# A change to a kernel

A Trainium2 kernel in raw Bass. Each change is traced through the code before it is run; then its result is given, and at the end why.

## The inputs

From the reference program:

~~~python
D_MODEL = 1024
BATCH = 1
SEQ = 256
DEPTH = 2
GRID_W = 64
CTX_LEN = 256
EPS = 1e-6
CONV_DIM = 512
CONV_K = 31
MLSTM_HEADS = 4
MLSTM_DIM = 1024
MLSTM_HEAD_DIM = MLSTM_DIM // MLSTM_HEADS
MLSTM_CHUNK = 64
M_INIT = -1e30
ATTN_HEADS = 8
ATTN_KV_HEADS = 2
ATTN_GROUP = ATTN_HEADS // ATTN_KV_HEADS
ATTN_HEAD_DIM = 64
ATTN_DIM = ATTN_HEADS * ATTN_HEAD_DIM
KV_DIM = ATTN_KV_HEADS * ATTN_HEAD_DIM
Q_BLOCK = 128
ROPE_THETA = 10000.0
D_FF = 2816
FFN_CONV_K = 3
N_BRANCH = 3
IN_SIZES = (2 * CONV_DIM, 3 * MLSTM_DIM, MLSTM_DIM, 4 * MLSTM_HEADS, ATTN_DIM, KV_DIM, KV_DIM, N_BRANCH * D_MODEL)
N_IN = sum(IN_SIZES)
HEAD_DIM = 64
ROT_DIM = HEAD_DIM // 4
ROPE_THETA_2 = 500000.0
DIFF_HEADS = 4
DIFF_VDIM = 2 * HEAD_DIM
SB_HEADS = 8
MOBA_HEADS = 8
MOBA_BLOCK = 256
MOBA_TOPK = 3
MOBA_Q_CHUNK = 64
FFN_DIM = 2816
NORM_EPS = 1e-6
DIFF_QK_W = DIFF_HEADS * 2 * HEAD_DIM
DIFF_W = DIFF_HEADS * DIFF_VDIM
SB_W = SB_HEADS * HEAD_DIM
MOBA_W = MOBA_HEADS * HEAD_DIM
def setup_inputs(seed=0):
    out = dict(first_inputs(seed))
    for name, value in second_inputs(seed + 1).items():
        if name != "x":
            out[name + "_2"] = value
    return out
def setup_inputs(seed=0):
    import zlib
    import numpy as np
    out = dict(_drawn_inputs(seed))
    spreads = {}
    factors = {'norm1_w': 4.37,
     'norm2_w': 4.007,
     'branch_gate_b': 8.0,
     'conv_dw_b': 3.169,
     'conv_ln_w': 6.954,
     'conv_ln_b': 5.573,
     'mlstm_norm_w': 8.0,
     'q_norm_w': 8.0,
     'k_norm_w': 8.0,
     'ffn_conv_b': 3.202,
     'diff_norm_g_2': 16.924,
     'g_ffn1_pre_2': 11.202,
     'g_ffn1_post_2': 22.498,
     'g_mix_post_2': 12.475,
     'g_ffn2_pre_2': 15.287,
     'g_ffn2_post_2': 30.911,
     'lam_q1_2': 2.833,
     'g_mix_pre_2': 3.004}
    for name, (base, spread) in spreads.items():
        noise = np.random.default_rng([zlib.crc32(name.encode()), seed]).standard_normal(out[name].shape)
        drawn = base * np.exp(spread * noise) if base else spread * noise
        out[name] = jnp.asarray(drawn.astype(out[name].dtype))
    for name, factor in factors.items():
        out[name] = (out[name] * factor).astype(out[name].dtype)
    return out
~~~

## The kernel

This version passes the check below. Parts that the changes do not touch are left out, as marked.

~~~python
from contextlib import ExitStack
import numpy as np
import concourse.bass as bass
from concourse import mybir
F32 = mybir.dt.float32
ACT = mybir.ActivationFunctionType
ALU = mybir.AluOpType
AX = mybir.AxisListType
P = 128
D = 1024
KD = D // P
SEQ = 256
CTX = 256
NT = CTX + SEQ
X0 = CTX
# ... lines 16 to 26 left out
FF = 2816
FK = FF // P
# ... lines 29 to 49 left out
BANKS = 8
SUM_RING = 3
# ... lines 52 to 72 left out
    at, out = 0, {}
# ... lines 74 to 138 left out
        self.bank, self.n, self.per = bank, n, per
class Block:
    def __init__(self, slot, n, per, cols):
        self.slot, self.n, self.per, self.cols, self.after = slot, n, per, cols, None
# ... lines 143 to 145 left out
class Pair:
    def __init__(self, units, h, first):
        self.units, self.h, self.wide = units, h, h == 2 * P
        self.order = [1, 5, 2, 6, 3, 7, 4] if first else [1, 2, 7, 6, 5, 3, 4]
        if self.wide:
            two_six, one_seven, three_four, five = units
            self.at = {1: (one_seven, 0), 7: (one_seven, 1), 2: (two_six, 0), 6: (two_six, 1),
                       3: (three_four, 0), 4: (three_four, 1), 5: (five, 0)}
# ... lines 154 to 159 stand in the diff
    def unit(self, p):
        return self.at[p][0]
    def columns(self, p, n=1):
        a = self.at[p][1] * self.h
        return slice(a, a + n * self.h)
class Plan:
    def __init__(self):
        self.bank_uses, self.slot_uses = [0] * BANKS, [0] * RING
        self.bank_at = self.slot_at = 0
        self.units, self.blocks, self.weights, self.pairs, self.n_chunks = {}, {}, [], {}, 0
        self.per_bank, self.per_slot = [0] * BANKS, [0] * RING
    def take_units(self, name, n):
        out = []
        for _ in range(n):
            b = self.bank_at % BANKS
            out.append(Unit(b, self.bank_uses[b], self.per_bank))
            self.bank_uses[b] += 1
            self.bank_at += 1
        self.units.setdefault(name, []).extend(out)
        return out
# ... lines 180 to 185 stand in the diff
            self.take_blocks(name, "v2" if name == "sv2" else "gt2", 1, SLOT, first)
        self.take_at(name, 6 + g % 2)
        self.blocks[name][-1].after = self.units[name][-1]
# ... lines 189 to 199 left out
        units, blocks = self.take_units(name, n_units), self.take_blocks(name, dram, n_blocks, cols, first)
        for b, block in enumerate(blocks):
            block.after = units[((b + 1) * n_units + n_blocks - 1) // n_blocks - 1]
# ... lines 203 to 208 stand in the diff
    def pair(self, name, h, leads=True):
        units = self.take_units(name, 4 if h == 2 * P else 2)
        pairs = self.pairs.setdefault(name, [])
        pairs.append(Pair(units, h, leads and not pairs))
        return units
    def pair_in(self, name, h, j, leads=False):
        units = self.pair(name, h, leads)
# ... lines 216 to 238 left out
        units = self.pair(name, h, True)
        block.after = units[2] if h == 2 * P else units[1]
# ... lines 241 to 260 left out
    plan = Plan()
# ... lines 262 to 336 left out
        units, blocks = plan.take_units(f"pj{l}", KD), plan.take_blocks(f"pj{l}", f"pj{l}", 2, SLOT)
# ... lines 338 to 366 left out
    plan.before2 = (list(plan.bank_uses), list(plan.slot_uses))
    plan.bank_at += -plan.bank_at % BANKS
    plan.slot_at += -plan.slot_at % RING
    plan.per_bank, plan.per_slot = [0] * BANKS, [0] * RING
# ... lines 371 to 405 left out
        plan.per_bank[b] = plan.bank_uses[b] - plan.before2[0][b]
    for s in range(RING):
        plan.per_slot[s] = plan.slot_uses[s] - plan.before2[1][s]
    plan.weights1, plan.weights2 = plan.weights[:n_weights], plan.weights[n_weights:]
# ... lines 410 to 441 left out
    at, out = 0, []
# ... lines 443 to 446 left out
class Tally:
    def __init__(self):
        self.made, self.taken = {}, {}
    def sent(self, sem, n=1):
        self.made[sem.name] = self.made.get(sem.name, 0) + n
        return self.made[sem.name]
    def at(self, sem, n):
        return n
    def next(self, sem, n=1):
        self.taken[sem.name] = self.taken.get(sem.name, 0) + n
        return self.taken[sem.name]
def build(nc, dram, out, plan, weights):
    ctx = ExitStack()
    with ctx:
        def sb(name, cols):
            return ctx.enter_context(nc.sbuf_tensor(name, [P, cols], F32))
        def sem(name):
            return ctx.enter_context(nc.semaphore(name))
# ... lines 465 to 473 left out
        res, hn = cut(res_t, 0, KD, NT), cut(h_t, 0, KD, NT)
# ... lines 475 to 480 left out
        wsum = cut(mixer_t, 0, SUM_RING, 3, NT)
# ... lines 482 to 484 left out
        at = iter(range(0, 480))
# ... lines 486 to 499 left out
        mark = little(1)
# ... lines 501 to 503 left out
        ident, ones, bd = cst("ident", P), cst("ones", P), cst("bd", P)
        eps, one = cst("eps"), cst("one")
# ... lines 506 to 530 left out
        merged2, yb = cut(osig_t, 0, KD, SEQ), cut(osig_t, 2048, KD, SEQ)
# ... lines 532 to 569 left out
        hnorm2, sq2, rope_t = cut(turned_t, 0, KD, SEQ), cut(turned_t, 2048, KD, SEQ), cut(turned_t, 2048, 2, SEQ)
        swapped = [cut(region_b, 0, KD, SEQ), cut(region_b, 5120, KD, SEQ)]
        dsq = cut(region_b, 4864, 2, 2, SEQ)
        bank = [ctx.enter_context(nc.psum_tensor(f"bank{b}", [P, 512], F32)) for b in range(BANKS)]
        conditions_landed, inputs_landed = sem("conditions_landed"), sem("inputs_landed")
        parameters_landed, constants_landed = sem("parameters_landed"), sem("constants_landed")
        slot_landed = [sem(f"slot{s}_landed") for s in range(RING)]
        bank_full = [sem(f"bank{b}_full") for b in range(BANKS)]
        bank_free = [sem(f"bank{b}_free") for b in range(BANKS)]
        out_stored = sem("out_stored")
        act_step, dve_step = sem("act_step"), sem("dve_step")
        cc_cleared, silu_c, mod_ready, res_ready, sq_ready, post_sq = (sem(n) for n in (
            "cc_cleared", "silu_c", "mod_ready", "res_ready", "sq_ready", "post_sq"))
        sum_ready, rstd_ready, scaled, h_ready, h2_ready, gate_abs = (sem(n) for n in (
            "sum_ready", "rstd_ready", "scaled", "h_ready", "h2_ready", "gate_abs"))
        gate_ln, gate_am, v_room, warg_ready, w_exp, pw_ready = (sem(n) for n in (
            "gate_ln", "gate_am", "v_room", "warg_ready", "w_exp", "pw_ready"))
        hr_ready, hnorm_ready, asq_ready, ars_ready, ars_used, aqn_ready = (sem(n) for n in (
            "hr_ready", "hnorm_ready", "asq_ready", "ars_ready", "ars_used", "aqn_ready"))
        aqk_ready, amax_ready, aexp_ready, anorm_ready, zarg_ready, apt_ready = (sem(n) for n in (
            "aqk_ready", "amax_ready", "aexp_ready", "anorm_ready", "zarg_ready", "apt_ready"))
        conv_done, lnx_ready, lsq_ready, lnr_ready, lnz_ready = (sem(n) for n in (
            "conv_done", "lnx_ready", "lsq_ready", "lnr_ready", "lnz_ready"))
        conv_h, merged_ready, cv_mid, silu_ready, hid_ready, lam_prod = (sem(n) for n in (
            "conv_h", "merged_ready", "cv_mid", "silu_ready", "hid_ready", "lam_prod"))
        rope_ready, ob_ready = (sem(n) for n in (
            "rope_ready", "ob_ready"))
        sums_made, sums_used, one_copied, hid2_ready, turned_ready, mix_step, chunk_done = (sem(n) for n in (
            "sums_made", "sums_used", "one_copied", "hid2_ready", "turned_ready", "mix_step", "chunk_done"))
        gains_ready = sem("gains_ready")
        qk_pair, swap_landed = sem("qk_pair"), [sem(f"swap{i}_landed") for i in range(2)]
        pre_sq, pre_sum, mix_scaled, hnorm2_ready = sem("pre_sq"), sem("pre_sum"), sem("mix_scaled"), sem("hnorm2_ready")
        isums_made, isums_used, conv_gated, osig_ready, aq_copied = (sem(n) for n in (
# ... lines 603 to 608 stand in the diff
            per_layer = use.per[use.bank if isinstance(use, Unit) else use.slot]
            n = use.n
            if i.__class__ is not int or i:
# ... lines 612 to 615 left out
        def emptied(eng, u, l=0):
            eng.wait_ge(bank_free[u.bank], count(u, 0, l) + 1)
# ... lines 618 to 635 left out
        def _(sp):
            inputs = [(con[:, 0:NCON_FIRST], dram["con"][:, 0:NCON_FIRST]), (res[:, :, 0:CTX], dram["ctx"]),
                      (res[:, :, X0:NT], dram["x"])]
            def wait_done(b, i=0, i_step=0, l=0):
# ... lines 640 to 643 left out
                else:
                    sp.wait_ge(bank_full[b.after.bank], count(b.after, i, l, i_step) + 1)
# ... lines 646 to 713 left out
        def _(pe):
            T = Tally()
            def begin(u, i=0, l=0, step=1):
                n = count(u, i, l, step)
                if n.__class__ is not int or n > 0:
                    pe.wait_ge(bank_free[u.bank], n)
# ... lines 720 to 730 left out
            def gemm(name, src, c0, c1, l=0, ready=None, after=None):
                units, blocks = plan.units[name], plan.blocks[name]
                n_full = len(blocks) // RING
                def body(i, first, n):
                    for r in range(n):
                        b = blocks[first + r]
                        landed(b, i, l)
                        for m in range(2):
                            u = units[2 * (first + r) + m]
                            begin(u, i, l)
                            product(bank[u.bank][:, 0:c1 - c0], b, m * KD, src, c0, c1,
                                    ready=(lambda k: pe.wait_ge(ready, T.next(ready)))
                                    if ready is not None and first + r + m == 0 and i.__class__ is int else None
                                    ).then_inc(bank_full[u.bank], 1)
# ... lines 745 to 760 left out
            def column_sums(name, lhs, src_tiles, waits, l=0, midway=None):
                u = plan.units[name][0]
                begin(u, 0, l)
                n = src_tiles[0].shape[-1]
                for k, s in enumerate(src_tiles):
                    if midway and k == len(src_tiles) // 2:
                        midway()
                    for w in waits[k]:
                        pe.wait_ge(w, T.next(w))
                    mm = nc.tensor.matmul(bank[u.bank][:, 0:n], lhs, s, start=k == 0, stop=k == len(src_tiles) - 1)
                mm.then_inc(bank_full[u.bank], 1)
            def norm_sums(name, c0, l=0, midway=None):
                column_sums(name, ones, [hn[:, k, c0:NT] for k in range(KD)], [[sq_ready]] * KD, l, midway)
            def norm_sum(name, c0, l=0):
                column_sums(name, ones, [hn[:, 0, c0:NT]], [[sum_ready]], l)
# ... lines 776 to 781 left out
            def rows(l, c):
# ... lines 783 to 787 left out
                mm.then_inc(bank_full[u.bank], 1)
            def rows_half(l, c, half):
# ... lines 790 to 794 left out
                row_products(u, b, half).then_inc(bank_full[u.bank] if half else chunk1_done, 1)
            def columns(l, c):
# ... lines 797 to 799 left out
                nc.tensor.transpose(bank[u.bank][:, 0:P], mrow[:, ROW_PLACE[c], :], ident).then_inc(bank_full[u.bank], 1)
# ... lines 801 to 808 left out
            def value_tile(l, h, t):
# ... lines 810 to 817 left out
                mm.then_inc(bank_full[u.bank], 1)
            def mlstm(l, full):
# ... lines 820 to 824 left out
                def weights_of(h, d):
# ... lines 826 to 828 left out
                    for n, u in enumerate(plan.units[f"pv{l}.{h}.{d}"]):
# ... lines 830 to 835 left out
                        mm.then_inc(bank_full[u.bank], 1)
                def running_max(h, d):
# ... lines 838 to 840 left out
                    nc.tensor.matmul(bank[u.bank][:, 0:NT - c0], ident[:, row:row + 1].to_broadcast([P, P]),
                                     gA[:, c0:NT], start=True, stop=True).then_inc(bank_full[u.bank], 1)
                def turn_head(h):
                    pe.wait_ge(hnorm_ready, T.next(hnorm_ready))
                    for f, u in enumerate(plan.units[f"hT{l}.{h}"]):
# ... lines 846 to 849 left out
                        mm.then_inc(bank_full[u.bank], 1)
                for h in range(HEADS):
                    for j, u in enumerate(plan.units[f"qk{l}.{h}"]):
# ... lines 853 to 857 left out
                        mm.then_inc(bank_full[u.bank], 1)
# ... lines 859 to 874 left out
            def head_norms(l, full):
                def after(m):
                    if 1 <= m <= 5:
# ... lines 878 to 881 left out
                        nc.tensor.matmul(bank[u.bank][:, 0:SEQ], cst("rot1", P), qa[:, i, X0:NT], start=True, stop=True
                                         ).then_inc(bank_full[u.bank], 1)
                    if m < 5:
# ... lines 885 to 888 left out
                        nc.tensor.matmul(bank[u.bank][:, 0:NT - c0], bd, asq[:, m % 2, c0:NT], start=True, stop=True
                                         ).then_inc(bank_full[u.bank], 1)
                return after
            def attention1(l, last_head, c0):
                def gate_half(m, half):
# ... lines 894 to 900 left out
                    if half:
                        mm.then_inc(bank_full[u.bank], 1)
                pe.wait_ge(aqk_ready, T.next(aqk_ready, 5))
                jobs = attention_jobs(l)
                def scores(n):
# ... lines 906 to 908 left out
                    for z, u in enumerate(plan.units[f"as{l}.{n}"]):
                        nc.tensor.matmul(bank[u.bank][:, 0:keys],
                                         qa[z * DH:(z + 1) * DH, i, q0 + q * P:q0 + (q + 1) * P],
                                         qa[z * DH:(z + 1) * DH, 4, 0:keys], start=True, stop=True
                                         ).then_inc(bank_full[u.bank], 1)
                def turn(n):
                    _, keys, _, _ = jobs[n]
                    emptied(pe, plan.units[f"as{l}.{n}"][1])
                    for q, u in enumerate(plan.units[f"at{l}.{n}"]):
# ... lines 918 to 921 left out
                        mm.then_inc(bank_full[u.bank], 1)
                def values(n):
                    _, keys, _, _ = jobs[n]
                    u = plan.units[f"ao{l}.{n // 2}"][0]
                    begin(u)
# ... lines 927 to 931 left out
                    mm.then_inc(bank_full[u.bank], 1)
                for n in range(-2, len(jobs)):
# ... lines 934 to 937 left out
                    if n >= 0 and n % 2:
                        values(n)
                    for m, half in gate_parts(l, n):
                        gate_half(m, half)
                    if 0 <= n + 1 < len(jobs):
                        turn(n + 1)
            def seven(b, s, pair, n, act, made, used, begins, ends, l=0, ring=wsum, midway=None):
                def quarter(q):
                    return lambda k: tile(b, q * n + k)
                def summed(i):
                    return lambda k: ring[:, s, i, k * P:(k + 1) * P]
                operands = {1: (quarter(0), act.b11, "b11"), 2: (quarter(1), act.b21, "b21"), 7: (quarter(2), act.t3, "t3"),
                            6: (summed(1), act.t2, "t2"), 5: (summed(0), act.t1, "t1"), 3: (summed(2), act.b22, "b22"),
                            4: (quarter(3), act.t4, "t4")}
                sums_before = {5: 1, 7: 2, 6: 3, 3: 4}
                waited = 0
                landed(b, 0, l)
                for x, p in enumerate(pair.order):
                    if midway and x == 4:
                        midway()
                    lhs, rhs, what = operands[p]
                    u = pair.unit(p)
                    if begins and p in pair.opens:
                        begin(u, 0, l)
                    if sums_before.get(p, 0) > waited:
                        pe.wait_ge(made, T.next(made, sums_before[p] - waited))
                        waited = sums_before[p]
                    for k in range(n):
                        act.wait(what, k)
                        mm = nc.tensor.matmul(bank[u.bank][:, pair.columns(p)], lhs(k), rhs(k),
                                              start=begins and p in pair.opens and k == 0,
                                              stop=ends and p in pair.fills and k == n - 1)
                    if ends and p in pair.fills:
                        mm.then_inc(bank_full[u.bank], 1)
                    if p == 3:
                        mm.then_inc(used, 1)
                return mm
            class Halves:
                def __init__(self, src, t1, t2, t4, k0, n, c0, h, wait, t3=None):
                    self.b11, self.b21 = (lambda k: src[:, k0 + k, c0:c0 + h]), (lambda k: src[:, k0 + n + k, c0:c0 + h])
                    self.t3 = t3 or (lambda k: src[:, k0 + k, c0 + h:c0 + 2 * h])
                    self.b22 = lambda k: src[:, k0 + n + k, c0 + h:c0 + 2 * h]
                    self.t1, self.t2, self.t4 = t1, t2, t4
                    self.wait = wait
            def in_pairs(l, c0):
# ... lines 983 to 987 left out
                def in_pair(name, j, x, midway=None):
                    pair = plan.pairs[name][j]
                    t1, t2, t4, t3 = in_turned(l, pair.wide)
                    act = Halves(hn, lambda k: t1[:, k, :], lambda k: t2[:, k, :], lambda k: t4[:, k, :], 0, KD // 2,
                                 0 if pair.wide else X0, pair.h, lead_wait if x == 0 else lambda what, k: None,
# ... lines 993 to 996 left out
            def merge1(l, c0, in_pair):
                h, w = (NT - c0) // 2, NT - c0
                for j in range(KD // 2):
# ... lines 1000 to 1005 left out
                    for m in (2 * j, 2 * j + 1):
                        u = plan.units[f"ap{l}"][m]
                        begin(u)
                        product(bank[u.bank][:, 0:w], b, 4 * (m % 4), oat, c0, NT, 4).then_inc(bank_full[u.bank], 1)
# ... lines 1010 to 1062 left out
            for l in range(DEPTH):
# ... lines 1064 to 1088 left out
                product(bank[uk.bank][:, 0:NT], b, 0, hn, 0, NT).then_inc(bank_full[uk.bank], 1)
# ... lines 1090 to 1094 left out
                mm.then_inc(bank_full[uv.bank], 1)
# ... lines 1096 to 1105 left out
                mm.then_inc(bank_full[u.bank], 1)
# ... lines 1107 to 1111 left out
                def place_gates():
# ... lines 1113 to 1115 left out
                    nc.tensor.matmul(bank[u.bank][:, :], cst("place", P), gbuf[:, 2, :], start=True, stop=True
                                     ).then_inc(bank_full[u.bank], 1)
# ... lines 1118 to 1140 left out
                for x, u in enumerate(plan.units[f"gateT{l}"]):
# ... lines 1142 to 1145 left out
                    mm.then_inc(bank_full[u.bank], 1)
                attention1(l, mlstm(l, full), c0)
                pe.wait_ge(conv_h, T.next(conv_h, CK))
                for m, u in enumerate(plan.units[f"pj{l}"]):
# ... lines 1150 to 1153 left out
                    product(bank[u.bank][:, 0:NT - c0], b, 4 * (m % 4), cacc, c0, NT, CK).then_inc(bank_full[u.bank], 1)
# ... lines 1155 to 1167 left out
            def ffn(f, l):
                base = (DEPTH + 2 * l + f - 1) * (FK + 3 * KD // 2) + 12 * (l + f - 1)
                for j, b in enumerate(plan.blocks[f"f{f}up"]):
                    act = Halves(hn, lambda k: hn[:, k, 0:P], lambda k: hn[:, 4 + k, 0:P], lambda k: hn[:, k, P:2 * P],
                                 0, KD // 2, X0, P, up_wait if j == 0 else lambda what, k: None)
                    seven(b, (base + j) % SUM_RING, plan.pairs[f"f{f}up"][j], KD // 2, act, sums_made, sums_used, True, True, l)
# ... lines 1174 to 1180 left out
                for q, b in enumerate(plan.blocks[f"f{f}dn"]):
                    p, c = divmod(q, 3)
                    n = HALF_TILES[c]
                    act = Halves(hid2, lambda k, c=c: hid2_t[0][:, 4 * c + k, :], lambda k, c=c: hid2_t[1][:, 4 * c + k, :],
                                 lambda k, c=c: hid2_t[2][:, 4 * c + k, :], 8 * c, n, 0, P,
                                 down_wait if p == 0 else lambda what, k: None)
                    last = seven(b, (base + FK + q) % SUM_RING, plan.pairs[f"f{f}dn"][p], n, act, sums_made, sums_used,
# ... lines 1188 to 1194 stand in the diff
                begin(u, 0, l)
                pe.wait_ge(lam_prod, T.next(lam_prod))
                nc.tensor.matmul(bank[u.bank][:, 0:2], ones, lamp, start=True, stop=True).then_inc(bank_full[u.bank], 1)
                base = (DEPTH + 2 * l + 1) * (FK + 3 * KD // 2) + (l + 1) * 12 - 12
                for j, b in enumerate(plan.blocks["qk2"]):
                    act = Halves(hn, lambda k: hn[:, k, 0:P], lambda k: hn[:, 4 + k, 0:P], lambda k: hn[:, k, P:2 * P],
                                 0, KD // 2, X0, P, up_wait if j == 0 else lambda what, k: None, lambda k: hn[:, 4 + k, P:2 * P])
                    seven(b, (base + j) % SUM_RING, plan.pairs["qk2"][j], KD // 2, act, sums_made, sums_used, True, True, l)
# ... lines 1203 to 1206 left out
                def value_part(u, b, t, ks):
                    cols = tile(b, 0, 2 * KD).rearrange("p (m k c) -> p k m c", m=2, k=KD)
                    for k in ks:
                        mm = nc.tensor.matmul(bank[u.bank][:, 0:2 * P].rearrange("p (m c) -> p m c", m=2),
                                              hnorm2[:, k, t * P:(t + 1) * P], cols[:, k],
                                              start=k == 0, stop=k == KD - 1)
                    return mm
                for x, b in enumerate(plan.blocks["v2"]):
                    landed(b, 0, l)
                    for t in range(2):
                        u = plan.units["v2"][2 * x + t]
                        begin(u, 0, l)
                        value_part(u, b, t, range(KD)).then_inc(bank_full[u.bank], 1)
                def filler_half(i, half):
# ... lines 1221 to 1232 left out
                    if half:
                        mm.then_inc(bank_full[u.bank], 1)
# ... lines 1235 to 1239 left out
                def scores(n):
# ... lines 1241 to 1249 left out
                    for x, (ta, a, tb, b, o) in enumerate(parts):
                        for z, u in enumerate(units):
                            mm = nc.tensor.matmul(bank[u.bank][:, o], qk2[z * DH:(z + 1) * DH, ta, a],
                                                  qk2[z * DH:(z + 1) * DH, tb, b], start=True, stop=True)
                            if x:
                                mm.then_inc(bank_full[u.bank], 1)
                def turn(n):
# ... lines 1257 to 1269 left out
                    mm.then_inc(bank_full[u.bank], 1)
                def values(n):
# ... lines 1272 to 1292 left out
                    mm.then_inc(bank_full[u.bank], 1)
                for n in range(-2, 24):
# ... lines 1295 to 1302 left out
                    if n in DIFF_NORM_AT:
                        x = DIFF_NORM_AT.index(n)
                        u = plan.units["dnorm"][x]
                        begin(u, 0, l)
                        pe.wait_ge(asq_ready, T.next(asq_ready))
                        nc.tensor.matmul(bank[u.bank][:, :].rearrange("p (a c) -> p a c", a=2), ones, dsq[:, x],
                                         start=True, stop=True).then_inc(bank_full[u.bank], 1)
                for b in GATE_ORDER:
# ... lines 1311 to 1314 left out
                    for m, u in enumerate(plan.units[f"pj2.{b}"]):
                        x = plan.blocks[f"pj2.{b}"][m // 4]
                        if m % 4 == 0:
                            landed(x, 0, l)
                        begin(u, 0, l)
# ... lines 1320 to 1326 stand in the diff
        def _(act):
            A = Tally()
            a_ = nc.scalar.activation
# ... lines 1330 to 1335 left out
            def full_bank(u, i=0, l=0, step=1):
                act.wait_ge(bank_full[u.bank], count(u, i, l, step) + 1)
# ... lines 1338 to 1348 left out
            def squares(src, c0, wait, ready):
                for k in range(KD):
                    wait(k)
                    a_(hn[:, k, c0:NT], src(k), ACT.Square).then_inc(ready, 1)
# ... lines 1353 to 1373 left out
            def out_squares(l, c0, p):
                act.wait_ge(res0_ready, A.next(res0_ready))
                a_(hn[:, 2 * p:2 * p + 2, c0:NT], res[:, 2 * p:2 * p + 2, c0:NT], ACT.Square).then_inc(post_sq, 2)
                A.sent(post_sq, 2)
            def dn_squares(p):
                act.wait_ge(res1_ready, A.next(res1_ready))
                a_(hn[:, 2 * p:2 * p + 2, :], res[:, 2 * p:2 * p + 2, :], ACT.Square).then_inc(post_sq, 2)
                A.sent(post_sq, 2)
            def pre_gain(name, l, p):
                for k in (2 * p, 2 * p + 1):
                    a_(hn[:, k, X0:NT], res[:, k, X0:NT], ACT.Copy, scale=p2(l, name, k)).then_inc(h2_ready, 1)
            def pre_square(p):
                a_(sq2[:, 2 * p:2 * p + 2, :], res[:, 2 * p:2 * p + 2, X0:NT], ACT.Square).then_inc(pre_sq, 1)
# ... lines 1387 to 1465 left out
            def conv_norm(l, c0, n):
                if n == MEAN_AT + 1:
                    for m in range(CK):
                        act.wait_ge(lnx_ready, A.next(lnx_ready))
                        a_(lsq[:, m, c0:NT], cacc[:, m, c0:NT], ACT.Square).then_inc(lsq_ready, 1)
# ... lines 1471 to 1507 left out
            for l in range(DEPTH):
# ... lines 1509 to 1546 left out
                for j in range(KD // 2):
# ... lines 1548 to 1555 left out
                    if j == 0:
# ... lines 1557 to 1559 left out
                        a_(gbuf[:, 1, :], gbuf[:, 1, :], ACT.Ln, bias=one).then_inc(gate_ln, 1)
# ... lines 1561 to 1660 left out
            def layer2(l):
# ... lines 1662 to 1669 left out
                    first_pair()
                    rstd_of(plan.units[name][0], SEQ, D, rstd[:, X0:NT], rstd_ready, l)
                def post(name, raw):
# ... lines 1673 to 1680 stand in the diff
                    full_bank(y, 0, l)
                    if before is not None:
                        emptied(act, before, l)
# ... lines 1684 to 1694 left out
                    A.next(hid2_ready, 2)
                def post_pairs(name, raw, gain):
                    table(EXP_LN)
# ... lines 1698 to 1707 stand in the diff
                            a_(yb[:, m, :], yb[:, m, :], ACT.Copy, scale=hpost[:, gain + m:gain + m + 1])
                    rstd_of(plan.units[name][0], SEQ, D, rstd[:, X0:NT], rstd_ready, l)
                pre("f1pre", lambda: first_product(0, plan.units["f1up"][0], None))
# ... lines 1711 to 1734 left out
                def exps(n):
# ... lines 1736 to 1740 left out
                    else:
# ... lines 1742 to 1744 left out
                        a_(au2[:, n % 2, :], au2[:, n % 2, :], ACT.Ln, bias=one).then_inc(aexp_ready, 1)
# ... lines 1746 to 1786 left out
                post("mpost", "wo2")
# ... lines 1788 to 1792 left out
        def _(dve):
            V = Tally()
            v = nc.vector
            def full_bank(u, i=0, l=0, step=1):
                dve.wait_ge(bank_full[u.bank], count(u, i, l, step) + 1)
            def step(ins):
                ins.then_inc(dve_step, 1)
# ... lines 1800 to 1812 stand in the diff
            partial = [0]
            def own_residual():
                dve.wait_ge(res_ready, V.at(res_ready, V.made["res_ready"]))
            def norm1(l, c0, gain, after_half=None, modulate=None):
                dve.wait_ge(rstd_ready, V.next(rstd_ready))
                for k in range(KD):
# ... lines 1819 to 1822 left out
                    for half, (a, b) in enumerate(((0, CTX), (X0, NT))):
                        if a < c0:
                            continue
                        ins = v.scalar_tensor_tensor(hn[:, k, a:b], res[:, k, a:b], gain[:, k, 1 - half:2 - half],
# ... lines 1827 to 1862 left out
            def mlstm(l, full):
# ... lines 1864 to 1867 left out
                def weights_of(h, d):
# ... lines 1869 to 1881 left out
                    def weigh(x):
# ... lines 1883 to 1888 left out
                        else:
                            ins.then_inc(pw_ready, 1)
                            V.sent(pw_ready)
                            dve.wait_ge(pw_ready, V.at(pw_ready, V.made["pw_ready"]))
                            v.tensor_copy(mark, one).then_inc(bank_free[u.bank], 1)
# ... lines 1894 to 1954 left out
            def head_norm(l, full):
# ... lines 1956 to 1965 left out
                def turn(i):
# ... lines 1967 to 1973 left out
                    dve.wait_ge(ars_used, V.at(ars_used, V.made["ars_used"]))
                    v.tensor_tensor(xl, xl, atmp, ALU.add).then_inc(aqk_ready, 1)
                    V.sent(aqk_ready)
                    dve.wait_ge(aqk_ready, V.at(aqk_ready, V.made["aqk_ready"]))
# ... lines 1978 to 2014 left out
            def conv_norm(l, c0):
# ... lines 2016 to 2025 left out
                v.tensor_copy(mark, one).then_inc(bank_free[u.bank], 1)
# ... lines 2027 to 2034 left out
            def merge(l, c0, w, pairs, in_last):
# ... lines 2036 to 2107 left out
                dve.wait_ge(res0_ready, V.at(res0_ready, V.made["res0_ready"]))
            taps_made, tap_step = [0] * DEPTH, [0] * CK
            def conv_taps(l, c0, n):
                seg = slice(0, 2) if c0 == 0 else slice(1, 2)
# ... lines 2112 to 2137 left out
            FFN2 = FK + 3 * KD // 2 + 12
# ... lines 2139 to 2158 left out
            def halves1(src, k0, n, c0, h, sums_, made, each, part=0, t3=None):
# ... lines 2160 to 2167 left out
                if part in (0, 2):
                    if each:
                        dve.wait_ge(made, V.next(made, each))
                    dve.wait_ge(turned1_ready, V.made["turned1_ready"])
# ... lines 2172 to 2218 left out
            def mix_first(pair, dst, first):
                h, seg = pair.h, dst[:, 0:4 * pair.h].rearrange("p (s c) -> p s c", c=pair.h)
# ... lines 2221 to 2232 left out
                v.tensor_tensor(seg[:, 2], bank[u.bank][:, pair.columns(7)], seg[:, 1], ALU.add).then_inc(bank_free[u.bank], 1)
            def mix_last(pair, dst):
                h, seg = pair.h, dst[:, 0:4 * pair.h].rearrange("p (s c) -> p s c", c=pair.h)
# ... lines 2236 to 2247 left out
                v.tensor_tensor(seg[:, 1:3], bank[u.bank][:, pair.columns(3, 2)].rearrange("p (s c) -> p s c", c=h),
                                seg[:, 1:3], ALU.add).then_inc(bank_free[u.bank], 1)
            def first_modulation(l, half):
# ... lines 2251 to 2259 left out
                dve.wait_ge(mod_ready, V.at(mod_ready, V.made["mod_ready"]))
# ... lines 2261 to 2267 left out
            for l in range(DEPTH):
# ... lines 2269 to 2295 left out
                def conv_product(j):
                    dve.wait_ge(conv_gated, V.next(conv_gated))
                    x, seg = in_mix(l, conv_mix(l, j)), slice(0, 2) if full else slice(1, 2)
# ... lines 2299 to 2356 left out
                def segs(a):
# ... lines 2358 to 2431 left out
                dve.wait_ge(res1_ready, V.at(res1_ready, V.made["res1_ready"]))
            v.tensor_copy(mark, one).then_inc(res_ready, KD)
            V.made["res_ready"] = KD
            def layer2(l):
# ... lines 2436 to 2458 left out
                def sums(x):
                    if x == per_layer:
                        if l + 1 < DEPTH:
                            sums_of(l + 1, 0)
                    elif x == per_layer + 1:
                        if l + 1 < DEPTH:
                            sums_of(l + 1, 1)
                    else:
                        sums_of(l, x)
                def halves(src, k0, n, c0, t1, t2, t4, made, upto, part=0, t3=None):
                    b11, b12 = src[:, k0:k0 + n, c0:c0 + P], src[:, k0:k0 + n, c0 + P:c0 + 2 * P]
                    b21, b22 = src[:, k0 + n:k0 + 2 * n, c0:c0 + P], src[:, k0 + n:k0 + 2 * n, c0 + P:c0 + 2 * P]
                    dve.wait_ge(made, upto)
# ... lines 2472 to 2474 left out
                    if part in (0, 2):
                        dve.wait_ge(turned_ready, V.made["turned_ready"])
# ... lines 2477 to 2483 left out
                def mix_y(j, y, dst):
                    dve.wait_ge(one_copied, V.next(one_copied))
                    full_bank(y, 0, l)
                    seg = dst.rearrange("p (s c) -> p s c", c=P)
                    v.tensor_tensor(seg[:, 0:2], bank[y.bank][:, P:3 * P].rearrange("p (s c) -> p s c", c=P),
# ... lines 2489 to 2501 stand in the diff
                    name, base = f"f{f}dn", (f - 1) * FFN2 + FK
                    units = plan.units[name]
                    for p in range(KD // 2):
                        for c in range(3):
                            if 3 * p + c + 2 < 3 * KD // 2:
                                sums(base + 3 * p + c + 2)
                        if p:
                            mix_x(units[2 * p - 2], units[2 * p - 1], yb[:, 2 * p - 2:2 * p, :].rearrange("p a c -> p (a c)"))
                        if p == KD // 2 - 1:
                            sums(FK + 3 * KD // 2 if f == 1 else per_layer)
                            sums((FK + 3 * KD // 2 if f == 1 else per_layer) + 1)
                        mix_y(p, units[2 * p], yb[:, 2 * p:2 * p + 2, :].rearrange("p a c -> p (a c)"))
                        if p >= 2:
                            if p > 2:
                                own(partial[0])
                            dve.wait_ge(post_sq, V.next(post_sq, 2 if p == 2 else 1))
                            ins = v.tensor_tensor(hn[:, 0:2, X], hn[:, 0:2, X], hn[:, 2 * p - 2:2 * p, X], ALU.add)
                            if p < KD // 2 - 1:
# ... lines 2520 to 2532 stand in the diff
                    both = [P, 2, SEQ]
                    def add(k, scaled_at):
                        own(scaled_at)
                        v.tensor_tensor(res[:, k:k + 2, X], res[:, k:k + 2, X], yb[:, k:k + 2, :], ALU.add).then_inc(res_ready, 2)
                        V.sent(res_ready, 2)
                    for k in range(0, KD, 2):
                        last = step(v.tensor_tensor(yb[:, k:k + 2, :], yb[:, k:k + 2, :],
                                                    rstd[:, X].unsqueeze(1).to_broadcast(both), ALU.mult))
# ... lines 2541 to 2545 left out
                def up(name):
                    base = (int(name[1]) - 1) * FFN2
# ... lines 2548 to 2580 left out
                for j in range(12):
# ... lines 2582 to 2596 left out
                    if j < 8:
                        emptied(dve, units[2 * j + 1], l)
                        v.tensor_copy(mark, one).then_inc(qk_pair, 1)
# ... lines 2600 to 2604 left out
                for i in range(2):
                    dve.wait_ge(swap_landed[i], 16 * 6 * (l + 1))
                    for x in range(4):
# ... lines 2608 to 2614 left out
                        dve.wait_ge(rope_ready, V.at(rope_ready, V.made["rope_ready"]))
# ... lines 2616 to 2758 left out
def layouts(inp):
# ... lines 2760 to 2767 left out
    for l in range(DEPTH):
# ... lines 2769 to 2781 left out
        pair = interleaved(f["ffn_conv_w"][l][:, :FF], f["ffn_conv_w"][l][:, FF:])
# ... lines 2783 to 2856 left out
~~~

## The check

Each version is built for the chip and then run in the instruction-level simulator with its race detector on. The run must end, and the outputs must be finite and agree with the reference within bounds. A version can fail by a data race, a semaphore race, a deadlock, NaN or inf, wrong values, a read of memory that it has not written, or a refusal by the build. The simulator fills memory that was never written with NaN and refuses most reads of bytes that still belong to an earlier tile.

## Change 1, to the kernel above

~~~diff
--- before.py
+++ after.py
@@ -154,6 +154,11 @@
         else:
             y, x = units
             self.at = {1: (y, 0), 2: (y, 1), 6: (y, 2), 7: (y, 3), 5: (x, 0), 3: (x, 1), 4: (x, 2)}
+        self.ends()
+    def apart(self, five):
+        self.at[5] = (five, 0)
+        self.ends()
+    def ends(self):
         order = self.order
         self.opens = {p for i, p in enumerate(order) if all(self.at[o][0] is not self.at[p][0] for o in order[:i])}
         self.fills = {p for i, p in enumerate(order) if all(self.at[o][0] is not self.at[p][0] for o in order[i + 1:])}
@@ -180,6 +185,7 @@
     def take_at(self, name, b):
         self.units.setdefault(name, []).append(Unit(b, self.bank_uses[b], self.per_bank))
         self.bank_uses[b] += 1
+        return self.units[name][-1]
     def filler2(self, i):
         name, first, g = filler_of(i)
         if g % 2 == 0:
@@ -203,6 +209,8 @@
     def paired_down(self, name, first_chunk):
         for p in range(KD // 2):
             units = self.pair(name, P)
+            if p == KD // 2 - 1:
+                self.pairs[name][p].apart(self.take_at(f"{name}5", (units[0].bank + 4) % BANKS))
             for c in range(3):
                 block = self.take_blocks(name, name, 1, 4 * HALF_TILES[c] * P, 3 * p + c)[0]
                 block.after = units[1] if c == 2 else Chunk(1, first_chunk + 2 * p + c)
@@ -603,6 +611,7 @@
             "isums_made", "isums_used", "conv_gated", "osig_ready", "aq_copied"))
         branch_gated, res0_ready, lsq_summed = sem("branch_gated"), sem("res0_ready"), sem("lsq_summed")
         last_sq, gates1_ready, gates2_ready = sem("last_sq"), sem("gates1_ready"), sem("gates2_ready")
+        outer_mixed = sem("outer_mixed")
         psums_made, psums_used, one1_copied, taps_done, turned1_ready, chunk1_done, res1_ready = (sem(n) for n in (
             "psums_made", "psums_used", "one1_copied", "taps_done", "turned1_ready", "chunk1_done", "res1_ready"))
         def count(use, i=0, l=0, step=1):
@@ -1188,7 +1197,17 @@
                                  c == 0, c == 2, l)
                     if c < 2:
                         last.then_inc(chunk_done, 1)
-                column_sums(f"f{f}post", ones, [hn[:, k, X0:NT] for k in (0, 1, 6, 7)], [[sum_ready], [], [last_sq], []], l)
+                u = plan.units[f"f{f}post"][0]
+                begin(u, 0, l)
+                pe.wait_ge(sum_ready, T.next(sum_ready))
+                for k in range(2):
+                    nc.tensor.matmul(bank[u.bank][:, 0:SEQ], ones, hn[:, k, X0:NT], start=k == 0, stop=False)
+                segs = hnorm2[:, 0:2, :].rearrange("p a (s c) -> p (a s) c", c=P)
+                pe.wait_ge(last_sq, T.next(last_sq))
+                nc.tensor.matmul(bank[u.bank][:, 0:SEQ].rearrange("p (s c) -> p s c", c=P), ones, segs[:, 0:4:3], start=False, stop=False)
+                pe.wait_ge(last_sq, T.next(last_sq))
+                nc.tensor.matmul(bank[u.bank][:, P:SEQ], ones, segs[:, 1], start=False, stop=False)
+                nc.tensor.matmul(bank[u.bank][:, 0:P], ones, segs[:, 2], start=False, stop=True).then_inc(bank_full[u.bank], 1)
             def layer2(l):
                 ffn(1, l)
                 u = plan.units["lam"][0]
@@ -1320,7 +1339,7 @@
                         product(bank[u.bank][:, 0:SEQ], x, 4 * (m % 4), ob2[:, 4 * b:4 * b + 4], 0, SEQ, 4
                                 ).then_inc(bank_full[u.bank], 1)
                 gemm("wo2", merged2, 0, SEQ, l, ready=merged_ready)
-                norm_sum("mpost", X0, l)
+                column_sums("mpost", ones, [hn[:, k, X0:NT] for k in (0, 6, 7)], [[sum_ready], [last_sq], [last_sq]], l)
                 ffn(2, l)
             layers(layer2)
         @block.scalar
@@ -1673,8 +1692,9 @@
                     table(EXP_LN)
                     for m, u in enumerate(plan.units[raw]):
                         full_bank(u, 0, l)
-                        a_(hn[:, m, X0:NT], bank[u.bank][:, 0:SEQ], ACT.Square).then_inc(post_sq, 1)
-                        A.sent(post_sq)
+                        squared = post_sq if m < KD - 2 else last_sq
+                        a_(hn[:, m, X0:NT], bank[u.bank][:, 0:SEQ], ACT.Square).then_inc(squared, 1)
+                        A.sent(squared)
                         a_(yb[:, m, :], bank[u.bank][:, 0:SEQ], ACT.Copy, scale=p2(l, name, m)).then_inc(bank_free[u.bank], 1)
                     rstd_of(plan.units[name][0], SEQ, D, rstd[:, X0:NT], rstd_ready, l)
                 def first_product(j, y, before):
@@ -1698,10 +1718,18 @@
                     units = plan.units[raw]
                     for p in range(KD // 2):
                         first_product(p, units[2 * p], units[2 * p - 4] if p >= 2 else None)
-                        emptied(act, units[2 * p + 1], l)
-                        squared = post_sq if p < KD // 2 - 1 else last_sq
-                        a_(hn[:, 2 * p:2 * p + 2, X0:NT], yb[:, 2 * p:2 * p + 2, :], ACT.Square).then_inc(squared, 1)
-                        act.wait_ge(squared, A.sent(squared))
+                        if p < KD // 2 - 1:
+                            emptied(act, units[2 * p + 1], l)
+                            a_(hn[:, 2 * p:2 * p + 2, X0:NT], yb[:, 2 * p:2 * p + 2, :], ACT.Square).then_inc(post_sq, 1)
+                            act.wait_ge(post_sq, A.sent(post_sq))
+                        else:
+                            squares = hnorm2[:, 0:2, :].rearrange("p a (s c) -> p (a s) c", c=P)
+                            segs = yb[:, KD - 2:KD, :].rearrange("p a (s c) -> p (a s) c", c=P)
+                            act.wait_ge(outer_mixed, A.next(outer_mixed))
+                            a_(squares[:, 0:4:3], segs[:, 0:4:3], ACT.Square).then_inc(last_sq, 1)
+                            emptied(act, units[2 * p + 1], l)
+                            a_(squares[:, 1:3], segs[:, 1:3], ACT.Square).then_inc(last_sq, 1)
+                            act.wait_ge(last_sq, A.sent(last_sq, 2))
                         if p == 0:
                             act.wait_ge(gains_ready, l + 1)
                         for m in (2 * p, 2 * p + 1):
@@ -1800,13 +1828,13 @@
                 return V.sent(dve_step)
             def own(n):
                 dve.wait_ge(dve_step, V.at(dve_step, n))
-            def summed(k, c0):
+            def summed(k, c0, n=KD):
                 dve.wait_ge(post_sq, V.next(post_sq))
                 if k > 1:
                     own(partial[0])
                 if k:
                     ins = v.tensor_tensor(hn[:, 0, c0:NT], hn[:, 0, c0:NT], hn[:, k, c0:NT], ALU.add)
-                    if k < KD - 1:
+                    if k < n - 1:
                         partial[0] = step(ins)
                     else:
                         ins.then_inc(sum_ready, 1)
@@ -2489,13 +2517,16 @@
                                     one2[:, j % 2, :].unsqueeze(1).to_broadcast([P, 2, P]), ALU.add).then_inc(mix_step, 1)
                     dve.wait_ge(mix_step, V.at(mix_step, V.sent(mix_step)))
                     v.tensor_tensor(seg[:, 2], bank[y.bank][:, 3 * P:4 * P], seg[:, 1], ALU.add).then_inc(bank_free[y.bank], 1)
-                def mix_x(y, x, dst):
-                    full_bank(x, 0, l)
+                def mix_x(y, x, dst, five=None, outer=mix_step):
+                    full_bank(five or x, 0, l)
                     seg = dst.rearrange("p (s c) -> p s c", c=P)
                     dve.wait_ge(bank_free[y.bank], count(y, 0, l) + 1)
-                    v.tensor_tensor(seg[:, 1:4:2], seg[:, 1:3], bank[x.bank][:, 0:P].unsqueeze(1).to_broadcast([P, 2, P]),
-                                    ALU.add).then_inc(mix_step, 1)
-                    dve.wait_ge(mix_step, V.at(mix_step, V.sent(mix_step)))
+                    v.tensor_tensor(seg[:, 1:4:2], seg[:, 1:3], bank[(five or x).bank][:, 0:P].unsqueeze(1).to_broadcast([P, 2, P]),
+                                    ALU.add).then_inc(outer, 1)
+                    dve.wait_ge(outer, V.at(outer, V.sent(outer)))
+                    if five:
+                        full_bank(x, 0, l)
+                        v.tensor_copy(mark, one).then_inc(bank_free[five.bank], 1)
                     v.tensor_tensor(dst[:, P:3 * P], bank[x.bank][:, P:3 * P], dst[:, P:3 * P], ALU.add
                                     ).then_inc(bank_free[x.bank], 1)
                 def post_pairs(f):
@@ -2520,13 +2551,13 @@
                                 partial[0] = step(ins)
                             else:
                                 ins.then_inc(sum_ready, 1)
-                    mix_x(units[6], units[7], yb[:, 6:8, :].rearrange("p a c -> p (a c)"))
+                    mix_x(units[6], units[7], yb[:, 6:8, :].rearrange("p a c -> p (a c)"), plan.units[f"{name}5"][0], outer_mixed)
                     rescaled(f == 1 or l + 1 < DEPTH)
                 def post(raw):
-                    for k in range(KD):
-                        summed(k, X0)
-                        if k in (KD - 3, KD - 2):
-                            sums(FFN2 + k - KD + 3)
+                    for k in range(KD - 2):
+                        summed(k, X0, KD - 2)
+                        if k >= KD - 4:
+                            sums(FFN2 + k - KD + 4)
                     rescaled(True)
                 def rescaled(norm_follows):
                     dve.wait_ge(rstd_ready, V.next(rstd_ready))
~~~

### Trace

1. Hunks in order.
   - `Pair`: `opens`/`fills` move into `ends()`; `apart(five)` remaps product 5.
   - `take_at` returns its unit.
   - `paired_down`: for p = 3, product 5 gets its own unit in bank `(units[0].bank + 4) % 8`, under `f{f}dn5`.
   - New semaphore `outer_mixed`.
   - PE `ffn`: the post sum is written out, reading `hn` tiles 0, 1 and four 128-column segments in `hnorm2`.
   - PE `mpost`: sums tiles 0, 6, 7, waiting on `sum_ready` and `last_sq` twice.
   - ACT `post`: tiles 6, 7 increment `last_sq`.
   - ACT `post_pairs`: the last pair is squared in two parts into `hnorm2`.
   - DVE `summed` takes n; `mix_x` takes `five` and `outer`; `post` loops over 6 tiles with shifted `sums`.

2. `Pair.apart`. Pair 3 is not the first, so its order is [1, 2, 7, 6, 5, 3, 4]. Unit y holds 1, 2, 6, 7; five holds 5; x holds 3 and 4 at columns P and 2P. After `ends()`, opens = {1, 5, 3} and fills = {6, 5, 4}. In `seven`, c = 0 gives `begin` for y, five and x with one start each; c = 2 gives one `bank_full` increment each. Product 3 now starts bank x, and product 4 lands at other columns with the bits clear, so it overwrites: the PSUM page's idiom of one start per bank. Columns 0:P of x are never written; does anything read them? `mix_x` reads x only at `P:3 * P`. No.

3. Which bank is five, and does its count agree? With y3 in bank b, the eight units are b+2, b+3 (p = 0), b+4, b+5 (p = 1), b+6, b+7, b, b+1. Five is b+4, last used by y of p = 1. `take_at` records the use count without advancing `bank_at`, so the next unit handed out is b+2, and the later use of b+4 gets a count one higher. Units share the `per_bank` list, filled from `bank_uses`, so layer 1's counts include the extra use. The release is one increment: `v.tensor_copy(mark, one).then_inc(bank_free[five.bank], 1)`. One fill, one release per layer.

4. Can PE stall at `begin(five)`? It needs y1 freed, by `mix_y(1)`, which DVE runs in iteration p = 1. The sums for p = 3 are blocks 9, 10, 11: 9 and 10 come in iteration 2, 11 at the head of iteration 3, before `mix_x` for pair 2. Nothing in DVE's path to `mix_y(1)` needs PE's product 5 of p = 3. No cycle.

5. `mix_x(units[6], units[7], ..., five, outer_mixed)` on DVE. It waits five full and y released, then writes segments 1 and 3 from segments 1 and 2 plus five. It waits `outer` before releasing five, so the PSUM read has completed. Then `full_bank(x)` and `dst[:, P:3 * P]` gets products 3 and 4. Segment 3 is final after the first instruction; segment 0 is final in `mix_y`, whose first write DVE waited for through `mix_step`. So `outer_mixed` covers segments 0 and 3 for ACT.
   While DVE reads bank b+4, PE writes b+1 and then b+2; different banks, so no collision.

6. ACT reads of `yb`. After `outer_mixed`, `segs[:, 0:4:3]` picks indices 0 and 3; DVE meanwhile touches segments 1 and 2 only. Then `emptied(act, units[2 * p + 1], l)` waits for x's release, attached to the write of segments 1 and 2, and only then is `segs[:, 1:3]` read. The in-place scaling of `yb` follows `act.wait_ge(last_sq, A.sent(last_sq, 2))`, so both squares have finished reading. `outer_mixed` is sent once and taken once per call. The local name `squares` hides an ACT helper only inside `post_pairs`, where no printed line calls that helper.

7. Does the square overwrite live bytes of `turned_t`? `hnorm2[:, 0:2, :]` is its columns 0 to 511. `sq2` and `rope_t` start at 2048, clear of it. The mixer's readers of `hnorm2` printed are PE's `value_part` and similar products, all earlier in PE order than the f2 down products whose fill ACT waited for. The up products that read turned halves also precede them. The definition of `hid2_t` is left out, so whether it shares `turned_t` cannot be settled. If its first tiles did start there, columns 0 to 511 would hold c = 0 tiles, whose last readers precede product 5 of c = 2.
   Next writers of those bytes come after the norm: `rescaled` waits `rstd_ready`, which follows the bank's fill by PE's last sum. Closed for the printed users.

8. The column sum's arithmetic. Tile 6 is segments 0, 1; tile 7 is 2, 3. Columns 0:P need 0 + 2, columns P:2P need 1 + 3. The first strided matmul adds 0 to the left half and 3 to the right; then segment 1 goes to `P:SEQ`, segment 2 to `0:P`. Tiles 0 and 1 carry pairs 0 to 2: DVE adds `hn[2:4]` at p = 2 and `hn[4:6]` at p = 3. All eight tiles counted once. The start matmul covers all 256 columns, so later ones accumulate. The stop is on a half only; the PSUM page says the last flag has no effect, and `seven` already stops on one column part of a bank.
   Shapes: moving operand [P, 2, P] and output [P, 2, P], as `dnorm` uses. `hnorm2` is contiguous, so "p a (s c) -> p (a s) c" merges.

9. Tallies of `last_sq`: f1 sends 2, mpost 2, f2 2 per layer; PE takes 2 each. May the wait for the first be met by the second square? ACT is the only incrementer and, by the PSUM page, its queue is strict FIFO. The second square of a pair is also held back by `emptied`. `post_sq`: three in `post_pairs`, DVE takes 2 + 1; six in `post`, DVE takes six. Equal.

10. DVE `post`. k = 0 to 5 with n = 6: k = 1 to 4 set `partial`, k = 5 increments `sum_ready`. `sums(FFN2 + k - KD + 4)` runs for k = 4 and 5, giving FFN2 and FFN2 + 1, the same two blocks as before, one tile earlier. Could that block DVE for ever? It would wait for weights that need PE to progress through `wo2`. PE needs banks freed by ACT, and ACT's `post` waits only on `bank_full`, never on DVE. So PE and ACT finish independently and the sums arrive.

11. `hn` tiles 6, 7 in `mpost` were read by DVE and are now read by PE. The next writer of `hn`, `pre_gain`, follows the rescaled residual, hence `rstd_ready`, hence the bank's fill, which is PE's last read. Ordered.

12. Weighing. Counts of banks, `last_sq`, `post_sq`, `sum_ready` and `outer_mixed` balance, and the sums cover each segment once. The riskiest new access is ACT's write of squares into `hnorm2`, with part of `turned_t`'s layout left out; the next overwrite is closed by `dve.wait_ge(rstd_ready, V.next(rstd_ready))`, and earlier readers by PE order before five's fill. The second risk, ACT reading `yb` beside DVE, is closed by `act.wait_ge(outer_mixed, A.next(outer_mixed))`. The forecast is a pass.

Verdict before the run: it passes the check (chance of passing: 83 in 100).

### Result

The version passed the check. It also gave the right result on a Trainium2 chip.

## Why change 1 passed

A near version failed with a data race:

~~~text
PsumBankConflict: PSUM bank conflict (core 0): DVE READ(bank4) and the earlier PE WRITE(bank4) both use PSUM bank 4, partitions 0-31, and nothing orders them: the earlier instruction is PE instruction #6683 and engine DVE is only synchronized with PE instructions through #6677.
Prior Instruction I-9476 :  PE Matmult out=[dt.float32@bank4_set+256:[[512, 128], [1, 128]]] in=[dt.float32@region_a_set+9728:[[12304, 128], [1, 128]], dt.float32@weight_ring_set+3456:[[8192, 128], [1, 128]]] start_tensor_calc=False stop_tensor_calc=True tile_size=(128, 128) tile_position=(0, 0)  update:S[bank4_full]++1
[cut]
~~~

From that version to this one (the hunks that bear on the fault; 2 others are left out):

~~~diff
--- before.py
+++ after.py
@@ -155,4 +155,9 @@
             y, x = units
             self.at = {1: (y, 0), 2: (y, 1), 6: (y, 2), 7: (y, 3), 5: (x, 0), 3: (x, 1), 4: (x, 2)}
+        self.ends()
+    def apart(self, five):
+        self.at[5] = (five, 0)
+        self.ends()
+    def ends(self):
         order = self.order
         self.opens = {p for i, p in enumerate(order) if all(self.at[o][0] is not self.at[p][0] for o in order[:i])}
@@ -204,4 +210,6 @@
         for p in range(KD // 2):
             units = self.pair(name, P)
+            if p == KD // 2 - 1:
+                self.pairs[name][p].apart(self.take_at(f"{name}5", (units[0].bank + 4) % BANKS))
             for c in range(3):
                 block = self.take_blocks(name, name, 1, 4 * HALF_TILES[c] * P, 3 * p + c)[0]
@@ -604,5 +612,5 @@
         branch_gated, res0_ready, lsq_summed = sem("branch_gated"), sem("res0_ready"), sem("lsq_summed")
         last_sq, gates1_ready, gates2_ready = sem("last_sq"), sem("gates1_ready"), sem("gates2_ready")
-        fifth_summed, outer_mixed = sem("fifth_summed"), sem("outer_mixed")
+        outer_mixed = sem("outer_mixed")
         psums_made, psums_used, one1_copied, taps_done, turned1_ready, chunk1_done, res1_ready = (sem(n) for n in (
             "psums_made", "psums_used", "one1_copied", "taps_done", "turned1_ready", "chunk1_done", "res1_ready"))
@@ -943,5 +951,5 @@
                     if 0 <= n + 1 < len(jobs):
                         turn(n + 1)
-            def seven(b, s, pair, n, act, made, used, begins, ends, l=0, ring=wsum, midway=None, fifth=None):
+            def seven(b, s, pair, n, act, made, used, begins, ends, l=0, ring=wsum, midway=None):
                 def quarter(q):
                     return lambda k: tile(b, q * n + k)
@@ -973,6 +981,4 @@
                     if p == 3:
                         mm.then_inc(used, 1)
-                    if p == 5 and fifth:
-                        mm.then_inc(fifth, 1)
                 return mm
             class Halves:
@@ -1189,5 +1195,5 @@
                                  down_wait if p == 0 else lambda what, k: None)
                     last = seven(b, (base + FK + q) % SUM_RING, plan.pairs[f"f{f}dn"][p], n, act, sums_made, sums_used,
-                                 c == 0, c == 2, l, fifth=fifth_summed if q == 3 * KD // 2 - 1 else None)
+                                 c == 0, c == 2, l)
                     if c < 2:
                         last.then_inc(chunk_done, 1)
@@ -2512,16 +2518,14 @@
                     dve.wait_ge(mix_step, V.at(mix_step, V.sent(mix_step)))
                     v.tensor_tensor(seg[:, 2], bank[y.bank][:, 3 * P:4 * P], seg[:, 1], ALU.add).then_inc(bank_free[y.bank], 1)
-                def mix_x(y, x, dst, fifth=None, outer=mix_step):
-                    if fifth:
-                        dve.wait_ge(fifth, V.next(fifth))
-                    else:
-                        full_bank(x, 0, l)
+                def mix_x(y, x, dst, five=None, outer=mix_step):
+                    full_bank(five or x, 0, l)
                     seg = dst.rearrange("p (s c) -> p s c", c=P)
                     dve.wait_ge(bank_free[y.bank], count(y, 0, l) + 1)
-                    v.tensor_tensor(seg[:, 1:4:2], seg[:, 1:3], bank[x.bank][:, 0:P].unsqueeze(1).to_broadcast([P, 2, P]),
+                    v.tensor_tensor(seg[:, 1:4:2], seg[:, 1:3], bank[(five or x).bank][:, 0:P].unsqueeze(1).to_broadcast([P, 2, P]),
                                     ALU.add).then_inc(outer, 1)
                     dve.wait_ge(outer, V.at(outer, V.sent(outer)))
-                    if fifth:
+                    if five:
                         full_bank(x, 0, l)
+                        v.tensor_copy(mark, one).then_inc(bank_free[five.bank], 1)
                     v.tensor_tensor(dst[:, P:3 * P], bank[x.bank][:, P:3 * P], dst[:, P:3 * P], ALU.add
                                     ).then_inc(bank_free[x.bank], 1)
@@ -2548,5 +2552,5 @@
                             else:
                                 ins.then_inc(sum_ready, 1)
-                    mix_x(units[6], units[7], yb[:, 6:8, :].rearrange("p a c -> p (a c)"), fifth_summed, outer_mixed)
+                    mix_x(units[6], units[7], yb[:, 6:8, :].rearrange("p a c -> p (a c)"), plan.units[f"{name}5"][0], outer_mixed)
                     rescaled(f == 1 or l + 1 < DEPTH)
                 def post(raw):
~~~

The easiest place to break is DVE's early read of product 5 in the last pair, taken before products 3 and 4 are done. In this version `apart` gives product 5 its own bank: `self.at[5] = (five, 0)`. After `ends()`, 5 both opens and fills that unit, so its last matmul increments that bank's `bank_full`, and DVE's `full_bank(five or x, 0, l)` waits for exactly that. PE then goes on to products 3 and 4 in bank x, three banks away, while DVE reads five.

The near version kept 5, 3 and 4 in one bank and signalled after 5 with `fifth_summed`. DVE then read columns 0:P of bank x while PE still wrote the same bank. The message shows this: DVE READ(bank4) against a PE matmul writing from column 256 (product 4's place) that ends with `bank4_full` incremented; DVE was synchronized only through PE #6677, the write being #6683. The columns are disjoint, but the rule, from the PSUM page and the message alike, goes by bank and quadrant, not address.

The second new overlap, ACT squaring `segs[:, 0:4:3]` while DVE writes segments 1 and 2, is kept by `act.wait_ge(outer_mixed, A.next(outer_mixed))` and the later `emptied`.

The trace in hindsight. The forecast was right. Steps 2 and 5 decided it: product 5 alone in its bank, "different banks, so no collision". There are two false steps. Step 8 says that `dnorm` uses shapes [P, 2, P], but its operand `dsq[:, x]` and its output are [P, 2, SEQ]; the printed product with [P, 2, P] on both sides is `value_part`, so the form is still supported. Step 10 says "ACT's `post` waits only on `bank_full`, never on DVE"; the same function ends in `rstd_of(plan.units[name][0], ...)`, whose bank PE fills only after `sum_ready` from DVE. The conclusion stands, since the eight tiles' squares and bank releases come before that call. Step 7 rested on the left-out layout of `hid2_t`, and step 3 on the left-out line that heads the `per_bank` assignment. The pass, in the simulator and on the chip, settles both doubts for these inputs.

To carry over. When a change lets DVE or ACT read part of a PSUM result before the group is finished, check that no later matmul on TensorE still writes that bank in the same quadrants, even at other columns, and that the wait counts the fill of the bank being read.
